# A change to a kernel

A Trainium2 kernel in raw Bass. Each change is traced through the code before it is run; then its result is given, and at the end why.

## The inputs

From the reference program:

~~~python
D_MODEL = 1024
BATCH = 1
SEQ = 512
DEPTH = 1
DEC_BATCH = 8
DEC_SEQ = 8
PAST_LEN = 4096
PAGE_SIZE = 128
D_MIX = D_MODEL
D_POOL = D_MIX // 2
D_CONV = D_MIX - D_POOL
POOL_WINDOWS = (2, 4, 8, 16)
N_POOL_GROUPS = len(POOL_WINDOWS)
POOL_GROUP = D_POOL // N_POOL_GROUPS
POOL_STATE = max(POOL_WINDOWS) - 1
CONV_HEADS = 8
CONV_HEAD_DIM = D_CONV // CONV_HEADS
CONV_W = 3
D_IN = D_POOL + 3 * D_CONV
N_EXPERT_GROUPS = 4
EXPERTS_PER_GROUP = 8
N_EXPERTS = N_EXPERT_GROUPS * EXPERTS_PER_GROUP
TOP_K_IN_GROUP = 2
D_EXPERT = D_MODEL // 2
DEEPNORM_ALPHA = (2.0 * DEPTH) ** 0.25
DEEPNORM_BETA = (8.0 * DEPTH) ** -0.25
LN_EPS = 1e-5
kernel_name = "hymba_pool_shortconv_hiermoe_step"
_drawn_inputs = setup_inputs
def setup_inputs(seed: int = 0) -> dict:
    key = jax.random.key(seed)
    ks = jax.random.split(key, 20)
    f32 = jnp.float32
    nrm = lambda k, shape, s: jax.random.normal(k, shape, f32) * s
    return {
        "x_prompt": nrm(ks[0], (BATCH, SEQ, D_MODEL), 1.0),
        "x_sample": nrm(ks[1], (DEC_BATCH, DEC_SEQ, D_MODEL), 1.0),
        "state_pool": nrm(ks[2], (DEC_BATCH, POOL_STATE, D_POOL), 1.0),
        "state_conv": nrm(ks[3], (DEC_BATCH, CONV_W - 1, D_CONV), 1.0),
        "w_in": nrm(ks[4], (D_MODEL, D_IN), D_MODEL ** -0.5),
        "w_pool_map": nrm(ks[5], (N_POOL_GROUPS, POOL_GROUP, POOL_GROUP), POOL_GROUP ** -0.5),
        "pool_scale": 1.0 + nrm(ks[6], (D_POOL,), 0.02),
        "conv_w": nrm(ks[7], (CONV_W, D_CONV), CONV_W ** -0.5),
        "w_out": nrm(ks[8], (D_MIX, D_MODEL), D_MIX ** -0.5 * DEEPNORM_BETA),
        "ln1_g": 1.0 + nrm(ks[9], (D_MODEL,), 0.02),
        "ln1_b": nrm(ks[10], (D_MODEL,), 0.02),
        "w_group": nrm(ks[11], (D_MODEL, N_EXPERT_GROUPS), D_MODEL ** -0.5),
        "b_group": nrm(ks[12], (N_EXPERT_GROUPS,), 0.01),
        "w_expert": nrm(ks[13], (D_MODEL, N_EXPERTS), D_MODEL ** -0.5),
        "b_expert": nrm(ks[14], (N_EXPERTS,), 0.01),
        "w1": nrm(ks[15], (N_EXPERTS, D_MODEL, D_EXPERT), D_MODEL ** -0.5),
        "w3": nrm(ks[16], (N_EXPERTS, D_MODEL, D_EXPERT), D_MODEL ** -0.5),
        "w2": nrm(ks[17], (N_EXPERTS, D_EXPERT, D_MODEL), D_EXPERT ** -0.5 * DEEPNORM_BETA),
        "ln2_g": 1.0 + nrm(ks[18], (D_MODEL,), 0.02),
        "ln2_b": nrm(ks[19], (D_MODEL,), 0.02),
    }
def setup_inputs(seed=0):
    import zlib
    import numpy as np
    out = dict(_drawn_inputs(seed))
    spreads = {}
    factors = {'pool_scale': 11.355, 'b_group': 8.0, 'b_expert': 22.51, 'ln2_g': 8.368, 'ln2_b': 8.213}
    for name, (base, spread) in spreads.items():
        noise = np.random.default_rng([zlib.crc32(name.encode()), seed]).standard_normal(out[name].shape)
        drawn = base * np.exp(spread * noise) if base else spread * noise
        out[name] = __import__('jax').numpy.asarray(drawn.astype(out[name].dtype))
    for name, factor in factors.items():
        out[name] = (out[name] * factor).astype(out[name].dtype)
    return out
~~~

## The kernel

This version passes the check below. Parts that the changes do not touch are left out, as marked.

~~~python
from contextlib import ExitStack
import concourse.bass as bass
from concourse import mybir
F32 = mybir.dt.float32
F32R = mybir.dt.float32r
BF16 = mybir.dt.bfloat16
I32 = mybir.dt.int32
ALU = mybir.AluOpType
ACT = mybir.ActivationFunctionType
AX = mybir.AxisListType
P = 128
D = 1024
KD = D // P
SEQ = 512
NB, NS = 8, 8
T = SEQ + NB * NS
HALF = T // 2
NT = 5
ROWS = [P, P, P, P, NB * NS]
DP = 512
# ... lines 21 to 28 left out
EG, EPG = 4, 8
E = EG * EPG
NR = EG + E
F = 512
KF = F // P
SLOTS = 64
XTILES = (2 * T) // SLOTS
TILES = E + 1 + XTILES
NQ = (T - 1) // SLOTS
ALPHA = 2.0 ** 0.25
EPS = 1e-5
PAIR = 2 * SLOTS
PAIRS = E // 2
EARLY_BLOCKS = 9
YR, ZR = 4, 4
FAR = 8192.0
BLK = KD * F
FH = F // 2
DH = D // 2
# ... lines 48 to 60 stand in the diff
    loads = []
    for t in range(E + 1):
        loads += [(kind, t) for kind in ("w1", "w3")]
        loads += [("w2", s) for s in ([t - 1] if t < STAGGERED else [t - 1, t] if t == STAGGERED else [t]) if s >= 0]
# ... lines 65 to 79 stand in the diff
MORE = [HOME[n] for n in (-3, -2, -1)]
MORE_LANDED = [16 * HOME.count(b) for b in MORE]
def build(nc, x_prompt, x_sample, state_pool, state_conv, w_in, w_pool_map, pool_scale, conv_w, w_out,
          ln1_g, ln1_b, w_group, b_group, w_expert, b_expert, w1, w3, w2, ln2_g, ln2_b,
          y_prompt, y_sample, pool_prompt, conv_prompt, pool_sample, conv_sample):
    ctx = ExitStack()
    with ctx:
        def sem(name):
            return ctx.enter_context(nc.semaphore(name))
# ... lines 89 to 93 left out
        def at(name, offset, *shape, dt=F32):
            return nc.alloc_sbuf_tensor_at(name, [P, *shape], dt, offset=offset)
# ... lines 96 to 108 left out
        wout_part = [[at("w_out_high0", BLOCKS_AT + 4 * 6 * BLK, KD, DP, dt=F32R),
                      at("w_out_low0", BLOCKS_AT + 4 * 7 * BLK, KD, DP, dt=F32R)],
                     [at("w_out_high1", BLOCKS_AT, KD, DP, dt=F32R),
                      at("w_out_low1", BLOCKS_AT + 4 * 8 * BLK, KD, DP, dt=F32R)]]
        mix_low = at("mix_low", MIX_AT, KD, T, dt=F32R)
        mix_part = [mix_high, mix_low]
        io_flat = at("io", MIX_AT, 6 * D)[:, :]
        hot_first = at("hot_first", HOT_AT, 2, NT, SLOTS)
        silu = at("silu", HOT_AT + 4 * NT * PAIR, FH)[:, :]
        final_row = at("final_row", HOT_AT + 4 * NT * PAIR + 4 * FH, TILES, dt=I32)
        sample_row = at("sample_row", HOT_AT + 4 * NT * PAIR + 4 * FH + 224, TILES, dt=I32)
# ... lines 120 to 124 left out
        def sb(name, shape, dt=F32):
            offset, n = small[0], {F32: 4, I32: 4, BF16: 2}[dt]
            for size in shape[1:]:
                n *= size
            small[0] += (n + 31) // 32 * 32
            return nc.alloc_sbuf_tensor_at(name, shape, dt, offset=offset)
        equal_at = small[0]
# ... lines 132 to 137 stand in the diff
        hT = sb("hT", [P, 2, P])[:, :, :]
        ye_mem = sb("ye", [P, 2, DH])
        ident = sb("ident", [P, P])
        before_at = small[0]
        before = sb("before", [P, P], BF16)
        order = nc.alloc_sbuf_tensor_at("order", [1, E], I32, offset=before_at)
        ones = sb("ones", [P, P], BF16)
        iota = sb("iota", [P, SLOTS])
        slots = sb("slots", [P, SLOTS], BF16)
        rev = sb("rev", [P, EPG])
        edges = sb("edges", [P, NQ])
        tokval = sb("tokval", [P, NT])
# ... lines 150 to 159 left out
        first_row = sb("first_row", [P, TILES], I32)
        slot_gate = sb("slot_gate", [P, TILES])
        slot_first = sb("slot_first", [P, TILES])
        extra = sb("extra", [1, XTILES + 1], I32)
        def block_at(b):
            return tenth[:, :] if b == EARLY_BLOCKS else blocks[:, b, :]
        def in_block(b):
            return block_at(b).rearrange("p (k f) -> p k f", k=KD)
        def out_block(b):
            return block_at(b).rearrange("p (k d) -> p k d", k=KF)
        ye = [ye_mem[:, u, :] for u in range(2)] + [ye_more[:, u, :] for u in range(2)]
        prev = [prev_mem[:, w, :] for w in range(ZR)]
# ... lines 172 to 177 stand in the diff
        area = blocks[:, 5:7, :].rearrange("p a b -> p (a b)")
        vext = [area[:, i * VEXT:(i + 1) * VEXT] for i in range(2)]
        wsum = [area[:, (2 + i) * VEXT:(3 + i) * VEXT] for i in range(2)]
        pooled = area[:, 4 * VEXT:4 * VEXT + T]
        mixT = io_flat[:, 0:2 * NG * T].rearrange("p (j t) -> p j t", j=2 * NG)
        x1T = io_flat[:, NT * D:NT * D + D].rearrange("p (k t) -> p k t", k=KD)
        here = 2 * NG * T
        vtail = io_flat[:, here:here + NG * VTAIL].rearrange("p (j t) -> p j t", j=NG)
        here += NG * VTAIL
        poolT = io_flat[:, here:here + NG * NB * HIST].rearrange("p (j t) -> p j t", j=NG)
        here += NG * NB * HIST
        convT = io_flat[:, here:here + NG * NB * CHIST].rearrange("p (j t) -> p j t", j=NG)
        here += NG * NB * CHIST
        utail = io_flat[:, here:here + NG * UTAIL].rearrange("p (j t) -> p j t", j=NG)
        equal_flat = equal[:, :, :].rearrange("p a c -> p (a c)")
        pool_rows = ln1[:, 0, 0:DP]
        conv_rows = ln1[:, 0, DP:2 * DP]
        chan_rows = ln1[:, 1, 0:DP]
        counts = equal_flat[:, 0:HIST]
        xe = ln1[:, 0, :].rearrange("p (g d) -> p g d", g=2)
        xe_of = [xe, xe_odd[:, :, :]]
        xeT = ln1[:, 1, :].rearrange("p (k s) -> p k s", k=KD)
# ... lines 200 to 228 left out
        pos, quot, base, expert, tile_no, col, later, near, last_one = [take(NT * 2) for _ in range(9)]
        crowded, by_place, moved = take(E), take(E), take(E)
        busiest, found, shift = take(1), take(1), take(1)
# ... lines 232 to 238 stand in the diff
        value_loaded = [sem(f"value_loaded{c}") for c in range(NG)]
        win_loaded = [sem(f"win_loaded{c}") for c in range(1, 4)]
        wout_loaded = [sem(f"wout_loaded{h}") for h in range(2)]
# ... lines 242 to 245 left out
        fills_made = sem("fills_made")
# ... lines 247 to 253 left out
        in_act, in_dve = sem("in_act"), sem("in_dve")
# ... lines 255 to 260 left out
        tail_stored = sem("tail_stored")
        out_done, out_kept = sem("out_done"), sem("out_kept")
        x1_ready, x1_stored = sem("x1_ready"), sem("x1_stored")
# ... lines 264 to 267 left out
        logits_done, logits_kept = sem("logits_done"), sem("logits_kept")
        diff_ready, exp_ready = sem("diff_ready"), sem("exp_ready")
        mask_ready = sem("mask_ready")
# ... lines 271 to 280 stand in the diff
        h_turned, hT_ready = sem("h_turned"), sem("hT_ready")
        y_done, y_kept = sem("y_done"), sem("y_kept")
        y_filled = sem("y_filled")
# ... lines 284 to 299 left out
        block = ctx.enter_context(nc.Block())
        def wait(eng, semaphore, value):
            if not (isinstance(value, int) and value == 0):
# ... lines 303 to 309 left out
        def _(sp):
# ... lines 311 to 328 left out
            sp.dma_start(win_b, win[:, :, 2 * DP:3 * DP]).then_inc(win_loaded[0], 16)
            sp.dma_start(w_router[:, :, 0:EG], w_group.rearrange("(p k) c -> p k c", k=KD)).then_inc(router_loaded, 16)
            sp.dma_start(w_router[:, :, EG:NR], w_expert.rearrange("(p k) c -> p k c", k=KD)).then_inc(router_loaded, 16)
            sp.dma_start(b_router[:, 0:EG], b_group.partition_broadcast(P)).then_inc(router_loaded, 16)
            sp.dma_start(b_router[:, EG:NR], b_expert.partition_broadcast(P)).then_inc(router_loaded, 16)
            sp.wait_ge(rows_kept, 2)
            sp.dma_start(ln1[:, 0, :], ln1_g.partition_broadcast(P)).then_inc(ln1_loaded, 16)
# ... lines 336 to 342 stand in the diff
                    sp.dma_start(in_block(b), src.rearrange("(p c) f -> p c f", c=KD)).then_inc(block_loaded[b], 16)
            def load_out(b, e):
                src = w2[e] if isinstance(e, int) else w2[bass.DynSlice(e, 1)].rearrange("e f d -> (e f) d")
# ... lines 346 to 356 stand in the diff
                p = t if t <= SHARED else t - 1
                if p < EARLY:
                    return p
# ... lines 360 to 362 left out
            def load(n):
                kind, t = LOADS[n]
                if kind == "w3" and t == E:
                    e = expert_of(t)
                    src = w3[bass.DynSlice(e, 1)].rearrange("e d f -> (e d) f").rearrange("(p c) f -> p c f", c=KD)
                    for g, landed in ((0, block_loaded[HOME[n]]), (1, last_in_loaded)):
                        sp.dma_start(in_block(HOME[n])[:, g * KH:(g + 1) * KH, :],
                                     src[:, g * KH:(g + 1) * KH, :]).then_inc(landed, 16)
                elif kind == "w2" and t == E:
                    e = expert_of(t)
                    src = w2[bass.DynSlice(e, 1)].rearrange("e f d -> (e f) d").rearrange("(g p c) d -> p g c d", g=2, c=KF // 2)
                    for g, landed in ((0, block_loaded[HOME[n]]), (1, last_loaded)):
                        sp.dma_start(out_block(HOME[n])[:, 2 * g:2 * g + 2, :], src[:, g, :, :]).then_inc(landed, 16)
                elif kind == "w2":
                    load_out(HOME[n], expert_of(t))
                else:
                    load_in(HOME[n], {"w1": w1, "w3": w3}[kind], expert_of(t))
# ... lines 380 to 382 left out
            sp.dma_start(win_a, win[:, :, 3 * DP:4 * DP]).then_inc(win_loaded[1], 16)
            sp.wait_ge(w_low, 8)
            sp.dma_start(win_b, win[:, :, DP:2 * DP]).then_inc(win_loaded[2], 16)
# ... lines 386 to 390 left out
            load(1)
            load(2)
            sp.wait_ge(in_dve, 8)
            sp.wait_ge(utail_kept, NG)
            sp.wait_ge(tail_stored, 64)
            load(5)
            sp.wait_ge(out_done, NT)
            load(6)
            load(7)
            sp.wait_ge(out_done, 2 * NT)
            load(0)
# ... lines 402 to 420 stand in the diff
            n_more = sp.value_load(extra[0:1, XTILES:XTILES + 1], min_val=1, max_val=XTILES + 1)
            with sp.If(n_more > 1):
                with sp.Fori(1, n_more) as v:
                    sp.wait_ge(y_done, v + E)
                    e = sp.value_load(extra[0:1, bass.DynSlice(v - 1, 1)], min_val=0, max_val=E - 1)
                    load_in(MORE[0], w1, e)
                    load_in(MORE[1], w3, e)
                    load_out(MORE[2], e)
        @block.tensor
        def _(pe):
            x_view = x_tok[:, :, :].rearrange("p j (q k) -> p j k q", k=KD)
            pe.wait_ge(consts_made, 1)
            def turn_x(j):
                r = ROWS[j]
                pe.wait_ge(x_loaded[j], 16)
                for h in range(2):
# ... lines 437 to 439 left out
                    for i in range(4):
                        mm = pe.transpose(ps[:, b, i * r:(i + 1) * r], x_view[0:r, j, 4 * h + i, :], ident[0:r, 0:r])
                    mm.then_inc(x_turned, 1)
            for j in range(3):
                turn_x(j)
            def turn_rows():
                pe.wait_ge(rows_loaded, 80)
                for g in range(NG):
                    mm = pe.transpose(ps[:, 6, g * 120:(g + 1) * 120], pool_rows[0:120, g * P:(g + 1) * P],
                                      ident[0:120, 0:120])
                mm.then_inc(rows_turned, 1)
                for g in range(NG):
                    pe.transpose(ps[:, 7, g * 4:(g + 1) * 4], chan_rows[0:4, g * P:(g + 1) * P], ident[0:4, 0:4])
                    mm = pe.transpose(ps[:, 7, 16 + g * 16:32 + g * 16], conv_rows[0:16, g * P:(g + 1) * P],
                                      ident[0:16, 0:16])
                mm.then_inc(rows_turned, 1)
            def project(c):
# ... lines 457 to 462 left out
                for h in range(2):
# ... lines 464 to 468 left out
                    for i, (a, b) in enumerate(((0, 0), (0, 1), (1, 0))):
                        if a:
                            pe.wait_ge(w_low, c + 1)
                        for k in range(KD):
                            mm = pe.matmul(ps[:, 2 * (c % 2) + h, 0:HALF], w_part[a][:, c % 2, k, :],
                                           xT[b][:, k, h * HALF:(h + 1) * HALF], start=(i == 0 and k == 0),
                                           stop=(i == 2 and k == KD - 1))
                mm.then_inc(in_done, 1)
            def pool_map(g):
# ... lines 478 to 482 left out
                for h in range(2):
                    mm = pe.matmul(ps[:, 6 + h, 0:HALF], w_map[:, g, :], pooled[:, h * HALF:(h + 1) * HALF],
                                   start=True, stop=True)
                mm.then_inc(map_done, 1)
            def turn_tail(tail, n):
                for g in range(NG):
                    pe.transpose(ps[0:n, 4, g * P:(g + 1) * P], tail[:, g, 0:n], ident[:, :])
                    mm = pe.transpose(ps[0:NB * n, 5, g * P:(g + 1) * P], tail[:, g, n:n + NB * n], ident[:, :])
                mm.then_inc(tail_turned, 1)
# ... lines 492 to 511 left out
            def out_project(h, j):
# ... lines 513 to 520 left out
                for k in range(KD):
                    if o == 0:
                        pe.wait_ge(mix_is_low, k + 1)
                    for i, (a, b) in enumerate(((0, 0), (0, 1), (1, 0))):
                        mm = pe.matmul(ps[0:r, o % 4, :], mix_part[a][:, k, j * P:j * P + r],
                                       wout_part[h][b][:, k, :], start=(i == 0 and k == 0),
                                       stop=(i == 2 and k == KD - 1))
                mm.then_inc(out_done, 1)
            def turn_x1(j):
# ... lines 530 to 535 left out
                for k in range(KD):
                    mm = pe.transpose(ps[:, 4 + k // 4, (k % 4) * r:(k % 4 + 1) * r], x_view[0:r, j, k, :],
                                      ident[0:r, 0:r])
                    if k % 4 == 3:
                        mm.then_inc(x1_turned, 1)
# ... lines 541 to 543 left out
            def route(j):
# ... lines 545 to 548 left out
                for k in range(KD):
                    mm = pe.matmul(ps[0:r, 6 + j % 2, 0:NR], x1T[:, k, 0:r], w_router[:, k, :],
                                   start=(k == 0), stop=(k == KD - 1))
                mm.then_inc(logits_done, 1)
# ... lines 553 to 572 left out
            for i in range(NT):
                for j in range(i + 1):
                    r = ROWS[j]
                    mm = pe.matmul(ps[:, 5, i * E:(i + 1) * E], before[0:r, :] if j == i else ones[0:r, :],
                                   mask[0:r, j, :], start=(j == 0), stop=(j == i))
            mm.then_inc(pos_done, 1)
# ... lines 579 to 601 stand in the diff
                pe.wait_ge(xeT_ready, 2 * m)
                v = xe_of[m % 2].rearrange("p g d -> p (g d)").rearrange("p (q c) -> p c q", c=KD)
                for g in range(2):
                    for c in range(KH):
                        mm = pe.transpose(ps[:, BXT[g], c * P:(c + 1) * P], v[:, g * KH + c, :], ident[:, :])
                    mm.then_inc(xe_turned, 1)
            def into_hidden(kind, b, loads, seq, i, halfway=None):
                done, bank = (h1_done, B1) if kind == "w1" else (h_done, B3)
                w = in_block(b)
                wait(pe, silu_ready if kind == "w1" else h_ready, seq)
                pe.wait_ge(block_loaded[b], loads)
                for k in range(KD):
                    if halfway and k == KH:
                        halfway()
                    x = xeT[:, k, i * SLOTS:(i + 1) * SLOTS]
                    for g in range(2):
                        mm = pe.matmul(ps[64 * g:64 * g + 64, bank, 0:FH], x, w[:, k, g * FH:(g + 1) * FH],
                                       start=(k == 0), stop=(k == KD - 1))
                mm.then_inc(done, 1)
            def turn_hidden(seq):
                pe.wait_ge(h_ready, seq + 1)
                wait(pe, hT_ready, seq)
                v = h_rows.rearrange("p (q c) -> p c q", c=2)
                for c in range(2):
                    mm = pe.transpose(ps[:, BHT, c * P:(c + 1) * P], v[:, c, :], ident[:, :])
                mm.then_inc(h_turned, 1)
            def down(b, loads, seq, halfway=None):
                w = out_block(b)
                pe.wait_ge(block_loaded[b], loads)
                wait(pe, y_kept, seq)
                pe.wait_ge(hT_ready, seq + 1)
                for k in range(KF):
                    if halfway and k == KF // 2:
                        halfway()
                    for g in range(2):
                        mm = pe.matmul(ps[64 * g:64 * g + 64, BY, :], hT[:, k % 2, k // 2 * SLOTS:(k // 2 + 1) * SLOTS],
# ... lines 638 to 654 stand in the diff
                if t % 2 == 0:
                    pe.wait_ge(xeT_ready, t + 2)
                into_hidden("w1", *place("w1", t), t, t % 2)
                if t <= STAGGERED:
                    turn_hidden(t - 1)
                into_hidden("w3", *place("w3", t), t, t % 2, last_in_half if t == E else None)
                if t % 2:
                    turn_pair((t + 1) // 2)
                if t <= STAGGERED:
                    down(*place("w2", t - 1), t - 1)
# ... lines 665 to 668 left out
            def extra_tile(v):
                s = E + v
                into_hidden("w1", MORE[0], v * 16 + MORE_LANDED[0], s, 0)
                into_hidden("w3", MORE[1], v * 16 + MORE_LANDED[1], s, 0)
                turn_hidden(s)
                down(MORE[2], v * 16 + MORE_LANDED[2], s)
            def token_table():
                pe.wait_ge(table_rhs_ready, 1)
                for a in range(2 * NT):
                    for g in range(2):
                        mm = pe.matmul(ps[64 * g:64 * g + 64, 7, 0:3 * TILES], hot_col[:, a, :],
                                       slot_val[:, a, :, :].rearrange("p b c -> p (b c)"), start=(a == 0),
                                       stop=(a == 2 * NT - 1))
                mm.then_inc(table_done, 1)
# ... lines 683 to 691 left out
            with pe.If(n_more > 1):
                with pe.Fori(1, n_more) as v:
                    pe.wait_ge(more_fetched, v * 16)
                    pe.wait_ge(xeT_ready, v * 2 + 2 * PAIRS)
                    view = xe.rearrange("p g d -> p (g d)").rearrange("p (q c) -> p c q", c=KD)
                    for g in range(2):
                        for c in range(KH):
                            mm = pe.transpose(ps[:, BXT[g], c * P:(c + 1) * P], view[:, g * KH + c, :], ident[:, :])
                        mm.then_inc(xe_turned, 1)
                    pe.wait_ge(xeT_ready, v * 2 + (2 * PAIRS + 2))
                    extra_tile(v)
        @block.scalar
        def _(act):
            def copy(out, in_, **kw):
                return nc.scalar.activation(out, in_, ACT.Copy, **kw)
# ... lines 707 to 712 left out
            def high_of_w(c):
# ... lines 714 to 720 left out
                copy(w_part[0][:, c % 2, :, :], (win_a, win_b)[part % 2][:, :, g * P:(g + 1) * P]).then_inc(w_high, 1)
# ... lines 722 to 738 left out
            def keep_map(g):
                act.wait_ge(map_done, g + 1)
                nc.scalar.activation(mixT[:, g, 0:HALF], ps[:, 6, 0:HALF], ACT.Identity, scale=chan[:, g, 3:4])
                nc.scalar.activation(mixT[:, g, HALF:T], ps[:, 7, 0:HALF], ACT.Identity,
                                     scale=chan[:, g, 3:4]).then_inc(map_kept, 1)
            def keep_c(g):
# ... lines 745 to 747 left out
                copy(mixT[:, NG + g, HALF:T], ps[:, b + 1, 0:HALF]).then_inc(in_act, 1)
# ... lines 749 to 767 left out
            copy(wsum[1][0:NB * HIST, 0:DP], ps[0:NB * HIST, 5, :]).then_inc(tail_kept, 1)
            act.wait_ge(tail_kept, 1)
            act.dma_start(pool_prompt[0], wsum[0][0:HIST, 0:DP]).then_inc(tail_stored, 16)
            act.dma_start(pool_sample.rearrange("b h c -> (b h) c"), wsum[1][0:NB * HIST, 0:DP]).then_inc(tail_stored, 16)
# ... lines 772 to 774 left out
            def high_of_mix(k):
# ... lines 776 to 779 left out
                copy(mix_high[:, k, :], mixT[:, k, :]).then_inc(mix_is_high, 1)
            def high_of_wout(h):
# ... lines 782 to 784 left out
                copy(wout_part[h][0][:, :, :], (win_a, win_b)[h]).then_inc(wout_is_high, 1)
# ... lines 786 to 797 left out
            copy(equal_flat[0:NB * CHIST, 0:DP], ps[0:NB * CHIST, 5, :]).then_inc(tail_kept, 1)
            act.wait_ge(tail_kept, 2)
            act.dma_start(conv_prompt[0], pooled[0:CHIST, 0:DP]).then_inc(tail_stored, 16)
            act.dma_start(conv_sample.rearrange("b h c -> (b h) c"), equal_flat[0:NB * CHIST, 0:DP]).then_inc(tail_stored, 16)
            high_of_mix(7)
            high_of_wout(1)
            def keep_x1T(j):
                r = ROWS[j]
                for h in range(2):
# ... lines 807 to 809 left out
                    copy(x1T[:, 4 * h:4 * h + 4, 0:r],
                         ps[:, 4 + h, 0:4 * r].rearrange("p (k t) -> p k t", k=4)).then_inc(x1T_ready, 1)
            def deviation(n, r, eps_):
                act.wait_ge(var_ready, n + 1)
                nc.scalar.activation(std[0:r, :], mv[0:r, 1:2], ACT.Sqrt, bias=eps_[0:r, :]).then_inc(std_ready, 1)
# ... lines 815 to 817 left out
            for j in range(NT):
# ... lines 819 to 821 left out
                act.dma_start(x1_dram[j * P:j * P + ROWS[j], :], x_tok[0:ROWS[j], j, :]).then_inc(x1_stored, 16)
# ... lines 823 to 825 left out
            act.wait_ge(diff_ready, 2)
            nc.scalar.activation(top[:, 3, :], top[:, 2, :], ACT.Exp).then_inc(exp_ready, 1)
            def silu_of(seq):
# ... lines 829 to 842 stand in the diff
                    act.wait_ge(xe_turned, 2 * m + g + 1)
# ... lines 844 to 852 stand in the diff
                                                scale=slot_first[64 * i:64 * i + 64, bass.DynSlice(t, 1)])
                last.then_inc(y_filled, 1)
            def y_free(t):
# ... lines 856 to 858 left out
            def spread(t):
                act.wait_ge(var_ready, t + NT)
                nc.scalar.activation(std[:, :], rstd[:, 1, 1:2], ACT.Sqrt, bias=eps[:, 1:2]).then_inc(std_ready, 1)
            def fill(m, i):
# ... lines 863 to 877 stand in the diff
            for t in range(2, E):
                silu_of(t)
                if t == E - 1:
# ... lines 881 to 893 left out
            n_more = act.value_load(extra[0:1, XTILES:XTILES + 1], min_val=1, max_val=XTILES + 1)
            with act.If(n_more > 1):
                with act.Fori(1, n_more) as v:
                    keep_xeT(v + PAIRS)
# ... lines 898 to 904 left out
        def _(pool):
            g = nc.gpsimd
            g.memset(ident[:, :], 0.0).then_inc(fills_made, 1)
            g.memset(before[:, :], 1.0).then_inc(fills_made, 1)
            pool.wait_ge(fills_made, 2)
            g.affine_select(out=ident[:, :], in_=ident[:, :], compare_op=ALU.not_equal, fill=1.0, base=0,
                            pattern=[[-1, P]], channel_multiplier=1).then_inc(consts_made, 1)
            g.affine_select(out=before[:, :], in_=before[:, :], compare_op=ALU.is_gt, fill=0.0, base=0,
                            pattern=[[1, P]], channel_multiplier=-1)
            for i in range(2):
                g.memset(vext[i][:, 0:HIST], 0.0)
            g.iota(counts, [[1, HIST]], base=1, channel_multiplier=0,
                   allow_small_or_imprecise_dtypes=True).then_inc(fills_made, 1)
# ... lines 918 to 921 left out
            g.iota(iota[:, :], [[1, SLOTS]], base=0, channel_multiplier=0, allow_small_or_imprecise_dtypes=True)
            into = slots[:, :].rearrange("p (h e q o) -> p h e q o", h=2, e=8, q=2)
            g.iota(into[:, :, :, :, 0], [[32, 2], [1, 8], [16, 2]], base=0, channel_multiplier=0,
                   allow_small_or_imprecise_dtypes=True)
            g.iota(into[:, :, :, :, 1], [[32, 2], [-1, 8], [16, 2]], base=15, channel_multiplier=0,
# ... lines 927 to 935 stand in the diff
                v = vext[c % 2]
                pool.wait_ge(in_act, c + 1)
                g.tensor_copy(vtail[:, c, 0:HIST], v[:, PV - HIST:PV])
                pool.wait_ge(pooled_ready, c + 1)
# ... lines 940 to 949 left out
            def store_first(u, idx):
                return g.indirect_dma_start(out=first_rows[:, :], out_offset=rows_at(idx), in_=ye[u], in_offset=None,
# ... lines 952 to 961 left out
            def fetch(m):
                pool.wait_ge(xe_turned, 2 * m - 2)
                pool.wait_ge(y_filled, 2 * m - 2)
                rows_of(xe_of[m % 2], pair_row[:, m:m + 1]).then_inc(x_fetched[m % 2], 16)
            def rows_of(x, idx):
                return g.indirect_dma_start(out=x.rearrange("p g d -> p (g d)"), out_offset=None, in_=x1_dram[:, :],
                                            in_offset=rows_at(idx), bounds_check=last_token, oob_is_err=False)
# ... lines 969 to 971 left out
            def load(t):
                w = (t - 1) % ZR
                pool.wait_ge(first_stored[(t - 1) % 2], 16 * ((t - 1) // 2 + 1))
                wait(pool, final_stored[w], 32 * ((t - 1) // ZR))
                load_prev(w, final_row[:, t:t + 1]).then_inc(prev_loaded[w], 16)
# ... lines 977 to 980 left out
                send_sample(w, sample_row[:, t:t + 1]).then_inc(final_stored[w], 16)
            last_row = pool.to_reg(2 * T - 1)
# ... lines 983 to 993 stand in the diff
            store(0)
            pool.wait_ge(prev_cleared, 2)
            for t in range(2, E):
                if t < E - 1:
                    load(t - 1)
                store(t - 1)
                if t == E - 1:
                    load(t - 1)
                if t % 2 == 0 and t // 2 + 2 <= PAIRS:
# ... lines 1003 to 1005 left out
            load(E - 1)
            store(E - 1)
            send(E - 2)
            load(E)
# ... lines 1010 to 1012 left out
            n_more = pool.value_load(extra[0:1, XTILES:XTILES + 1], min_val=1, max_val=XTILES + 1)
            for w in range(ZR):
                pool.wait_ge(final_stored[w], 32 * (E // ZR))
            with pool.If(n_more > 1):
                store(E)
                with pool.Fori(1, n_more) as v:
# ... lines 1019 to 1021 left out
                    g.tensor_copy(row_idx[1][:, 1:2], token_row[:, bass.DynSlice(v + E, 1)]).then_inc(index_ready, 1)
                    pool.wait_ge(index_ready, v * 4)
                    pool.wait_ge(xe_turned, v * 2 + 2 * PAIRS)
                    pool.wait_ge(y_filled, v + E)
                    pool.sem_inc(issued, 1)
                    rows_of(xe, row_idx[1][:, 1:2]).then_inc(more_fetched, 16)
# ... lines 1028 to 1040 left out
        def _(dve):
# ... lines 1042 to 1044 left out
            def settled(ins):
                steps[0] += 1
                ins.then_inc(step, 1)
                dve.wait_ge(step, steps[0])
# ... lines 1049 to 1074 left out
            dve.wait_ge(fills_made, 3)
# ... lines 1076 to 1212 left out
            for k in range(2):
                last = v.tensor_tensor(picked[:, :, k, :].rearrange("p n (g e) -> p n g e", g=EG),
# ... lines 1215 to 1226 left out
            for i in range(2):
                last = v.scalar_tensor_tensor(slot_of[:, i, :], pos_of[:, :, i], 1.0, mask[:, :, i], ALU.add, ALU.mult)
            settled(last)
            settled(v.tensor_scalar(first_slot[:, :], first_slot[:, :], -1.0, None, ALU.add))
            for i in range(2):
                v.tensor_tensor(hot_first[:, i, :, :], slots[:, :].unsqueeze(1).to_broadcast([P, NT, SLOTS]),
                                slot_of[:, i, :].unsqueeze(2).to_broadcast([P, NT, SLOTS]), ALU.is_equal).then_inc(hot_ready, 1)
            settled(v.tensor_tensor(prod, pick, row(iota[:, 0:E], A), ALU.mult))
            settled(v.tensor_reduce(expert, prod, AX.X, ALU.add))
            dve.wait_ge(tail_stored, 64)
# ... lines 1237 to 1274 left out
            v.tensor_tensor(hot_col, row(slots[:, :], A), col.unsqueeze(2).to_broadcast([P, A, SLOTS]), ALU.is_equal)
            settled(v.tensor_tensor(hot_tile, row(iota[:, 0:TILES], A),
                                    tile_no.unsqueeze(2).to_broadcast([P, A, TILES]), ALU.is_equal))
# ... lines 1278 to 1281 left out
            for k in range(2):
                last = v.tensor_tensor(after[:, :, k], seq_no[:, :, k], seq_no[:, :, 1 - k], ALU.is_gt)
            settled(last)
            for k in range(2):
                last = v.tensor_tensor(after[:, :, k], after[:, :, k], tokval[:, :], ALU.mult)
            settled(last)
            for k in range(2):
                v.tensor_tensor(val5[:, :, k, 0, :], hot4[:, :, k, :],
                                tokval[:, :].unsqueeze(2).to_broadcast([P, NT, TILES]), ALU.mult)
                v.tensor_tensor(val5[:, :, k, 2, :], hot4[:, :, k, :],
                                after[:, :, k].unsqueeze(2).to_broadcast([P, NT, TILES]), ALU.mult)
                last = v.tensor_tensor(val5[:, :, k, 1, :], hot4[:, :, k, :],
                                       gates[:, :, k].unsqueeze(2).to_broadcast([P, NT, TILES]), ALU.mult)
            last.then_inc(table_rhs_ready, 1)
# ... lines 1296 to 1301 stand in the diff
                dve.wait_ge(h_done, seq + 1)
                v.scalar_tensor_tensor(h_rows, silu, slot_gate[:, bass.DynSlice(seq, 1)], ps[:, B3, 0:FH],
                                       ALU.mult, ALU.mult).then_inc(h_ready, 1)
# ... lines 1305 to 1307 left out
            def add_y(u, seq):
                dve.wait_ge(y_filled, seq + 1)
                dve.wait_ge(y_done, seq + 1)
                v.tensor_tensor(ye[u], ye[u], ps[:, BY, :], ALU.add).then_inc(y_kept, 1)
            own, other, both_of, gap = mv[:, :], rstd[:, 0, :], rstd[:, 1, :], rstd[:, 2, :]
            def finish(t, u, w, in_order, between=None):
                dve.wait_ge(y_kept, t + 1)
                in_order(v.tensor_tensor(prev[w], prev[w], ye[u], ALU.add))
# ... lines 1316 to 1340 left out
            def last_final():
                u, w = E % YR, (E - 1) % ZR
                dve.wait_ge(prev_loaded[w], 16 * ((E - 1) // ZR + 1))
                dve.wait_ge(y_filled, E + 1)
                settled(v.tensor_tensor(prev[w], prev[w], ye[u], ALU.add))
                dve.wait_ge(y_done, E + 1)
                settled(v.tensor_tensor(prev[w], prev[w], ps[:, BY, :], ALU.add))
                norm2(E, w, settled)
                v.tensor_tensor(ye[u], ye[u], ps[:, BY, :], ALU.add).then_inc(y_kept, 1)
                dve.sem_inc(prev_added, 1)
            products(0)
            swapped(iota[0:1, 0:E], by_place[0:1], moved[0:1])
            v.tensor_copy(order[0:1, :], by_place[0:1]).then_inc(order_ready, 1)
            v.tensor_scalar(slot_first[:, :], again, 0.0, None, ALU.is_equal)
# ... lines 1355 to 1367 stand in the diff
            settled(v.scalar_tensor_tensor(first_row[:, :], none, FAR, line, ALU.mult, ALU.add))
            settled(v.tensor_scalar(none, far, float(2 * SEQ), FAR, ALU.is_lt, ALU.mult))
            settled(v.scalar_tensor_tensor(sample_row[:, :], far, -float(2 * SEQ), none, ALU.add, ALU.add))
            keep_hT(0)
            settled(v.tensor_tensor(over[0:1], upto[0:1].unsqueeze(1).to_broadcast([1, XTILES, E]),
                                    iota[0:1, 0:XTILES].unsqueeze(2).to_broadcast([1, XTILES, E]), ALU.is_le))
            settled(v.tensor_reduce(over_n[0:1], over[0:1], AX.X, ALU.add))
            v.tensor_scalar(extra[0:1, 0:XTILES], over_n[0:1], float(E - 1), None, ALU.min)
            settled(v.tensor_scalar(near[0:1, 0:1], upto[0:1, E - 1:E], found[0:1], 1.0, ALU.subtract, ALU.add))
            settled(v.tensor_copy(extra[0:1, XTILES:XTILES + 1], near[0:1, 0:1]))
            dve.sem_inc(extra_ready, 1)
            dve.sem_inc(table_ready, 1)
# ... lines 1380 to 1399 left out
            with dve.If(n_more > 1):
                with dve.Fori(1, n_more) as i:
# ... lines 1402 to 1405 left out
                    count = [0]
                    def in_order(ins):
                        count[0] += 1
                        ins.then_inc(more_step, 1)
                        dve.wait_ge(more_step, i * 8 + (count[0] - 8))
# ... lines 1411 to 1415 left out
def kernel(**inputs):
# ... lines 1417 to 1421 left out
    for name in _INS:
        a = np.ascontiguousarray(inputs[name])
        arrays[f"in_{name}"] = a
        args.append(nc.dram_tensor(f"in_{name}", a.shape, mybir.dt.from_np(a.dtype), kind="ExternalInput").ap())
    for i, shape in enumerate(_OUTS):
        args.append(nc.dram_tensor(f"out_{i}", shape, F32, kind="ExternalOutput").ap())
# ... lines 1428 to 1430 left out
~~~

## The check

Each version is built for the chip and then run in the instruction-level simulator with its race detector on. The run must end, and the outputs must be finite and agree with the reference within bounds. A version can fail by a data race, a semaphore race, a deadlock, NaN or inf, wrong values, a read of memory that it has not written, or a refusal by the build. The simulator fills memory that was never written with NaN and refuses most reads of bytes that still belong to an earlier tile.

## Change 1, to the kernel above

~~~diff
--- before.py
+++ after.py
@@ -48,13 +48,14 @@
 KH = KD // 2
 B1, B3, BY, BHT = 0, 1, 2, 5
 BX, BXT = (3, 6), (4, 7)
+SECOND = (4, 6)
 BASE = 16512
 X_AT = BASE
 BLOCKS_AT = X_AT + 4 * NT * D
 MIX_AT = BLOCKS_AT + 4 * 9 * BLK
 HOT_AT = MIX_AT + 4 * NT * D
 SMALL_AT = HOT_AT + 4 * D
-EARLY = 4
+EARLY = 5
 SHARED = 8
 STAGGERED = E - 2
 def order_of_loads():
@@ -65,15 +66,9 @@
     return [(kind, t) for kind, t in loads if t != SHARED + 1]
 LOADS = order_of_loads()
 PLACE = {load: n for n, load in enumerate(LOADS)}
-def homes():
-    block, before = [], []
-    for n in range(len(LOADS)):
-        old = None if n < EARLY_BLOCKS or n == 11 else n - EARLY_BLOCKS if n < 11 else n - EARLY_BLOCKS - 1
-        before.append(old)
-        block.append(n if n < EARLY_BLOCKS else EARLY_BLOCKS if old is None else block[old])
-    return block, before
-HOME, BEFORE = homes()
-LANDED = [16 * HOME[:n + 1].count(b) for n, b in enumerate(HOME)]
+ORDERED = PLACE["w1", EARLY]
+HOME = [n % (EARLY_BLOCKS + 1) for n in range(len(LOADS))]
+LANDED = [16 * (n // (EARLY_BLOCKS + 1) + 1) for n in range(len(LOADS))]
 def place(kind, t):
     n = PLACE[kind, SHARED if t == SHARED + 1 else t]
     return HOME[n], LANDED[n]
@@ -132,6 +127,7 @@
         equal = sb("equal", [P, 2 * NT, SLOTS])
         token_row = nc.alloc_sbuf_tensor_at("token_row", [P, TILES], I32, offset=equal_at)
         pair_row = nc.alloc_sbuf_tensor_at("pair_row", [P, PAIRS + 1], I32, offset=equal_at + 224)
+        second_row = nc.alloc_sbuf_tensor_at("second_row", [P, 1], I32, offset=equal_at + 384)
         row_idx = [nc.alloc_sbuf_tensor_at(f"row_idx{j}", [P, 2], I32, offset=equal_at + 320 + 32 * j) for j in range(2)]
         ln1 = sb("ln1", [P, 2, D])
         h_rows = sb("h_rows", [P, FH])[:, :]
@@ -172,6 +168,7 @@
         ye_flat = ye_mem[:, :, :].rearrange("p a b -> p (a b)")
         w_map = ye_flat[:, 0:NG * P].rearrange("p (g e) -> p g e", g=NG)
         w_router = ye_flat[:, DP:DP + KD * NR].rearrange("p (k c) -> p k c", k=KD)
+        far_val = ye_flat[:, 2 * DP - NT:2 * DP]
         b_router = ye_flat[:, DP + KD * NR:DP + KD * NR + NR]
         win_a = blocks[:, 7, :].rearrange("p (k c) -> p k c", k=KD)
         win_b = blocks[:, 8, :].rearrange("p (k c) -> p k c", k=KD)
@@ -232,7 +229,7 @@
         hot_col = io_flat[:, 0:640].rearrange("p (a c) -> p a c", a=10)
         hot_tile = io_flat[:, 640:640 + 10 * TILES].rearrange("p (a c) -> p a c", a=10)
         slot_val = io_flat[:, 1152:1152 + 30 * TILES].rearrange("p (a b c) -> p a b c", a=10, b=3)
-        over = io_flat[:, 2688:2688 + XTILES * E].rearrange("p (a e) -> p a e", a=XTILES)
+        over = io_flat[:, 0:XTILES * E].rearrange("p (a e) -> p a e", a=XTILES)
         over_n = take(XTILES)
         ps = ctx.enter_context(nc.psum_tensor("ps", [P, 8, 512], F32))
         x_loaded = [sem(f"x_loaded{j}") for j in range(NT)]
@@ -271,10 +268,12 @@
         pos_done, count_done = sem("pos_done"), sem("count_done")
         table_rhs_ready = sem("table_rhs_ready")
         table_done, table_ready = sem("table_done"), sem("table_ready")
+        second_indexed, second_row_ready = sem("second_indexed"), sem("second_row_ready")
+        second_fetched, pairs_ready = sem("second_fetched"), sem("pairs_ready")
         extra_ready, order_ready = sem("extra_ready"), sem("order_ready")
         block_loaded = [sem(f"block_loaded{b}") for b in range(EARLY_BLOCKS + 1)]
         hot_ready = sem("hot_ready")
-        fetched, xe_kept = sem("fetched"), sem("xe_kept")
+        fetched = sem("fetched")
         xe_turned, xeT_ready = sem("xe_turned"), sem("xeT_ready")
         h1_done = sem("h1_done")
         h_done, silu_ready, h_ready = sem("h_done"), sem("silu_ready"), sem("h_ready")
@@ -336,7 +335,7 @@
             sp.dma_start(ln1[:, 1, :], ln1_b.partition_broadcast(P)).then_inc(ln1_loaded, 16)
             def load_in(b, w, e):
                 src = w[e] if isinstance(e, int) else w[bass.DynSlice(e, 1)].rearrange("e d f -> (e d) f")
-                if isinstance(e, int) and e < 2:
+                if isinstance(e, int) and e == 0:
                     sp.dma_start(in_block(b).rearrange("p (g c) f -> p g c f", g=2),
                                  src.rearrange("(g p c) f -> p g c f", g=2, c=KH)).then_inc(block_loaded[b], 16)
                 else:
@@ -346,11 +345,11 @@
                 sp.dma_start(out_block(b).rearrange("p (g c) d -> p g c d", g=2),
                              src.rearrange("(g p c) d -> p g c d", g=2, c=KF // 2)).then_inc(block_loaded[b], 16)
             def block_free(n):
-                if BEFORE[n] is None:
-                    sp.wait_ge(fetched, 2)
+                if n == EARLY_BLOCKS:
+                    sp.wait_ge(fetched, 1)
                     sp.wait_ge(x1_stored, 16 * NT)
                     return
-                kind, t = LOADS[BEFORE[n]]
+                kind, t = LOADS[n - EARLY_BLOCKS - 1]
                 sp.wait_ge({"w1": h1_done, "w3": h_done, "w2": y_done}[kind], t + 2 if t == SHARED else t + 1)
             chosen = {}
             def expert_of(t):
@@ -402,19 +401,16 @@
             load(3)
             load(4)
             load(8)
-            for n in range(EARLY_BLOCKS, EARLY_BLOCKS + 2):
+            for n in range(EARLY_BLOCKS, ORDERED):
                 block_free(n)
                 load(n)
             sp.wait_ge(order_ready, 1)
-            for n in range(EARLY_BLOCKS + 2, EARLY_BLOCKS + 4):
-                block_free(n)
-                load(n)
             sp.wait_ge(table_ready, 1)
             for g in range(2):
                 half = slice(g * DH, (g + 1) * DH)
                 sp.dma_start(ln2[64 * g:64 * g + 64, 0, :], ln2_g[half].partition_broadcast(SLOTS)).then_inc(ln2_loaded, 16)
                 sp.dma_start(ln2[64 * g:64 * g + 64, 1, :], ln2_b[half].partition_broadcast(SLOTS)).then_inc(ln2_loaded, 16)
-            for n in range(EARLY_BLOCKS + 4, len(LOADS)):
+            for n in range(ORDERED, len(LOADS)):
                 block_free(n)
                 load(n)
             sp.wait_ge(extra_ready, 1)
@@ -579,23 +575,32 @@
             for j in range(NT):
                 mm = pe.matmul(ps[:, 6, 0:E], ones[0:ROWS[j], :], mask[0:ROWS[j], j, :], start=(j == 0), stop=(j == NT - 1))
             mm.then_inc(count_done, 1)
-            def fetch_first(i, before_last=None):
-                pe.wait_ge(hot_ready, i + 1)
-                if i:
-                    pe.wait_ge(xe_kept, i)
-                    pe.wait_ge(y_filled, i)
+            def fetch_first():
+                pe.wait_ge(hot_ready, 1)
                 for j in range(NT):
-                    if before_last and j == NT - 1:
-                        before_last()
+                    if j == 2:
+                        pe.wait_ge(hot_ready, 2)
+                        for i in range(NT):
+                            mm = pe.matmul(ps[64:P, BY, 0:1], hot_first[:, 1, i, :], far_val[:, i:i + 1],
+                                           start=(i == 0), stop=(i == NT - 1))
+                        mm.then_inc(second_indexed, 1)
                     for g in range(2):
-                        mm = pe.matmul(ps[64 * g:64 * g + 64, BX[0], :], hot_first[:, i, j, :],
+                        mm = pe.matmul(ps[64 * g:64 * g + 64, BX[0], :], hot_first[:, 0, j, :],
                                        x_tok[:, j, g * DH:(g + 1) * DH], start=(j == 0), stop=(j == NT - 1))
                 mm.then_inc(fetched, 1)
-            def turn_first(i):
-                pe.wait_ge(xe_kept, i + 1)
-                v = xe[:, 0, :].rearrange("p (q c) -> p c q", c=KH)
+            def turn_first():
+                pe.wait_ge(y_filled, 1)
+                v = ye[0].rearrange("p (q c) -> p c q", c=KH)
                 for c in range(KH):
                     mm = pe.transpose(ps[:, BXT[0], c * P:(c + 1) * P], v[:, c, :], ident[:, :])
+                mm.then_inc(xe_turned, 1)
+            def turn_second():
+                pe.wait_ge(second_fetched, 16)
+                pe.wait_ge(xeT_ready, 1)
+                v = xe.rearrange("p g d -> p (g d)").rearrange("p (q c) -> p c q", c=KD)
+                for g in range(2):
+                    for c in range(KH):
+                        mm = pe.transpose(ps[:, SECOND[g], c * P:(c + 1) * P], v[:, g * KH + c, :], ident[:, :])
                 mm.then_inc(xe_turned, 1)
             def turn_pair(m):
                 pe.wait_ge(x_fetched[m % 2], 16 * ((m + 1) // 2))
@@ -638,17 +643,19 @@
                                        w[:, k, g * DH:(g + 1) * DH], start=(k == 0), stop=(k == KF - 1))
                 mm.then_inc(y_done, 1)
             def first_tiles():
-                fetch_first(0)
-                turn_first(0)
+                fetch_first()
+                turn_first()
                 pe.wait_ge(xeT_ready, 1)
                 into_hidden("w1", *place("w1", 0), 0, 0)
                 into_hidden("w3", *place("w3", 0), 0, 0)
+                pe.wait_ge(table_rhs_ready, 1)
+                turn_second()
                 token_table()
-                fetch_first(1, lambda: turn_hidden(0))
-                down(*place("w2", 0), 0, lambda: turn_first(1))
                 pe.wait_ge(xeT_ready, 2)
                 into_hidden("w1", *place("w1", 1), 1, 1)
+                turn_hidden(0)
                 into_hidden("w3", *place("w3", 1), 1, 1)
+                down(*place("w2", 0), 0)
                 pe.wait_ge(table_ready, 1)
                 turn_pair(1)
             def tile(t):
@@ -829,14 +836,22 @@
                 wait(act, h_ready, seq)
                 act.wait_ge(h1_done, seq + 1)
                 nc.scalar.activation(silu, ps[:, B1, 0:FH], ACT.Silu).then_inc(silu_ready, 1)
-            def keep_xe_first(i):
-                act.wait_ge(fetched, i + 1)
-                copy(xe[:, 0, :], ps[:, BX[0], :]).then_inc(xe_kept, 1)
-            def keep_xeT_first(i):
-                act.wait_ge(xe_turned, i + 1)
+            def keep_second_row():
+                act.wait_ge(tail_stored, 64)
+                copy(second_row[0:SLOTS, :], tokval[0:SLOTS, 0:1], scale=0.0, bias=FAR).then_inc(second_row_ready, 1)
+                act.wait_ge(second_indexed, 1)
+                copy(second_row[64:P, :], ps[64:P, BY, 0:1], bias=FAR).then_inc(second_row_ready, 1)
+            def keep_xeT_first():
+                act.wait_ge(xe_turned, 1)
                 for h in range(2):
-                    last = copy(xeT[:, h * KH:(h + 1) * KH, i * SLOTS:(i + 1) * SLOTS],
+                    last = copy(xeT[:, h * KH:(h + 1) * KH, 0:SLOTS],
                                 ps[:, BXT[0], :].rearrange("p (c g s) -> p c g s", c=KH, g=2)[:, :, h, :])
+                last.then_inc(xeT_ready, 1)
+            def keep_xeT_second():
+                act.wait_ge(xe_turned, 2)
+                for g in range(2):
+                    last = copy(xeT[:, g * KH:(g + 1) * KH, SLOTS:PAIR],
+                                ps[:, SECOND[g], :].rearrange("p (c s) -> p c s", c=KH)[:, :, SLOTS:PAIR])
                 last.then_inc(xeT_ready, 1)
             def keep_xeT(m):
                 for g in range(2):
@@ -844,9 +859,8 @@
                     copy(xeT[:, g * KH:(g + 1) * KH, :],
                          ps[:, BXT[g], :].rearrange("p (c s) -> p c s", c=KH)).then_inc(xeT_ready, 1)
             def fill_first():
+                act.wait_ge(fetched, 1)
                 copy(ye[0], ps[:, BX[0], :]).then_inc(y_filled, 1)
-            def fill_second():
-                nc.scalar.activation(ye[1], ps[:, BX[0], :], ACT.Identity, scale=slot_first[:, 1:2]).then_inc(y_filled, 1)
             def fill_y(u, x, i, t):
                 for g in range(2):
                     last = nc.scalar.activation(ye[u][64 * g:64 * g + 64, :], x[64 * i:64 * i + 64, g, :], ACT.Identity,
@@ -863,15 +877,14 @@
                 act.wait_ge(x_fetched[m % 2], 16 * ((m + 1) // 2))
                 y_free(2 * m + i)
                 fill_y((2 * m + i) % YR, xe_of[m % 2], i, 2 * m + i)
-            keep_xe_first(0)
+            keep_second_row()
             fill_first()
-            keep_xeT_first(0)
+            keep_xeT_first()
             silu_of(0)
-            keep_xe_first(1)
-            keep_xeT_first(1)
+            keep_xeT_second()
             silu_of(1)
             act.wait_ge(table_ready, 1)
-            fill_second()
+            fill_y(1, xe, 1, 1)
             keep_xeT(1)
             fill(1, 0)
             fill(1, 1)
@@ -927,9 +940,12 @@
                    allow_small_or_imprecise_dtypes=True)
             g.iota(rev[:, :], [[-1, EPG]], base=EPG, channel_multiplier=0, allow_small_or_imprecise_dtypes=True)
             g.iota(edges[:, :], [[SLOTS, NQ]], base=SLOTS, channel_multiplier=0, allow_small_or_imprecise_dtypes=True)
+            g.iota(far_val, [[P, NT]], base=-int(FAR), channel_multiplier=1, allow_small_or_imprecise_dtypes=True)
             g.iota(tokval[:, :], [[P, NT]], base=1, channel_multiplier=1,
                    allow_small_or_imprecise_dtypes=True).then_inc(fills_made, 1)
             pool.wait_ge(fills_made, 4)
+            g.memset(far_val[64:P, NT - 1:NT], 0.0).then_inc(fills_made, 1)
+            pool.wait_ge(fills_made, 5)
             g.memset(tokval[64:P, NT - 1:NT], 0.0).then_inc(consts_made, 1)
             pool.wait_ge(consts_made, 2)
             for c in range(NG):
@@ -983,11 +999,15 @@
             last_prompt_row = pool.to_reg(2 * SEQ - 1)
             last_sample_row = pool.to_reg(2 * NB * NS - 1)
             last_token = pool.to_reg(T - 1)
-            pool.wait_ge(table_ready, 1)
+            pool.wait_ge(second_row_ready, 2)
+            pool.wait_ge(x1_stored, 16 * NT)
+            rows_of(xe, second_row[:, :]).then_inc(second_fetched, 16)
+            pool.wait_ge(table_done, 1)
             g.memset(xe_odd[:, :, :], 0.0).then_inc(prev_cleared, 1)
             pool.wait_ge(prev_cleared, 1)
-            pool.wait_ge(x1_stored, 16 * NT)
+            pool.wait_ge(pairs_ready, 2)
             fetch(1)
+            pool.wait_ge(table_ready, 1)
             g.memset(prev_mem[:, :, :], 0.0).then_inc(prev_cleared, 1)
             fetch(2)
             pool.wait_ge(first_cleared, 16 * NT)
@@ -1296,6 +1316,12 @@
             dve.wait_ge(table_done, 1)
             token, again = ps[:, 7, 0:TILES], ps[:, 7, 2 * TILES:3 * TILES]
             none, line, far = [past_cnt.rearrange("p e q -> p (e q)")[:, i * TILES:(i + 1) * TILES] for i in range(3)]
+            settled(v.tensor_scalar(none, token, 0.0, FAR, ALU.is_equal, ALU.mult))
+            settled(v.scalar_tensor_tensor(none, token, -1.0, none, ALU.add, ALU.add))
+            for i in range(2):
+                half = slice(64 * i, 64 * i + 64)
+                v.tensor_copy(pair_row[half, :], none[half, i:i + 2 * PAIRS + 1:2]).then_inc(pairs_ready, 1)
+            v.tensor_copy(token_row[:, :], none)
             settled(v.tensor_copy(slot_gate[:, :], ps[:, 7, TILES:2 * TILES]))
             def products(seq):
                 dve.wait_ge(silu_ready, seq + 1)
@@ -1355,13 +1381,6 @@
             v.tensor_copy(line, token)
             settled(v.tensor_scalar(far, again, 2.0, row_shift[:, :], ALU.mult, ALU.add))
             settled(v.scalar_tensor_tensor(far, slot_first[:, :], FAR, far, ALU.mult, ALU.add))
-            settled(v.tensor_scalar(none, line, 0.0, FAR, ALU.is_equal, ALU.mult))
-            settled(v.scalar_tensor_tensor(none, line, -1.0, none, ALU.add, ALU.add))
-            v.tensor_copy(token_row[:, :], none)
-            for i in range(2):
-                half = slice(64 * i, 64 * i + 64)
-                last = v.tensor_copy(pair_row[half, :], none[half, i:i + 2 * PAIRS + 1:2])
-            settled(last)
             settled(v.tensor_tensor(none, line, again, ALU.is_equal))
             v.tensor_copy(final_row[:, :], far)
             settled(v.tensor_scalar(line, line, 2.0, row_shift[:, :], ALU.mult, ALU.add))
~~~

### Trace

1. The diff, in order.
 - Constants: `SECOND = (4, 6)`, `EARLY = 5`.
 - Weight ring: `HOME = n % 10`, `LANDED = 16 * (n // 10 + 1)`, `ORDERED = PLACE["w1", 5]`.
 - `second_row`: one int32 column at `equal_at + 384`.
 - `far_val`: the last 5 floats of `ye_flat`.
 - `over`: moves to `io_flat[:, 0:576]`.
 - Semaphores: `second_indexed`, `second_row_ready`, `second_fetched`, `pairs_ready` come; `xe_kept` goes.
 - SP: permuted weight layout for expert 0 only; block 9 waits `fetched` 1; loads 9 to 13 run before `order_ready`.
 - PE: one matmul gather (tile 0, bank 3), an index matmul in bank 2, `turn_second` into banks 4 and 6; `first_tiles` reordered.
 - ACT: `keep_second_row`, `keep_xeT_second`, `fill_y(1, xe, 1, 1)`.
 - Pool: `far_val` iota and memset, an indirect gather into `xe`, earlier `xe_odd` memset and `fetch(1)`.
 - DVE: `pair_row` and `token_row` computed right after `table_done`.

2. Ring numbering. The loads start w1_0, w3_0, w1_1, w3_1, w2_0, w1_2, w3_2, w2_1, w1_3, w3_3, w2_2, w1_4, w3_4, w2_3, w1_5, so `ORDERED` = 14. Loads 9 to 13 name experts 2 to 4, and `if p < EARLY: return p` gives integers. There are 99 - 3 = 96 loads. Load 10 waits w1_0 (`h1_done` 1), 11 waits `h_done` 1, 12 `h1_done` 2, 13 `h_done` 2. In the middle, w1_8 is load 23, so load 33 waits `h1_done` 10, the second use by tile 9. Loads 93 to 95 live in blocks 3, 4, 5; each has had 10 loads, so `MORE_LANDED` is 160 and the extra loop's `v * 16 + 160` agrees. The split last loads add 16 to `block_loaded` and the rest elsewhere. Each reload follows the last use, so no wait is met by a later load. The ring closes.

3. Does SP's new wait on `h_done` 2 before `order_ready` deadlock? Tile 1 needs w1_1 and w3_1 (loads 2, 3) and `xeT_ready` 2. PE then needs `h_ready` 1 from DVE's `products(0)`, which follows `table_done` and needs tile 0 only. `keep_hT(0)` needs `turn_hidden(0)`, which PE issues after w1_1 and before its `table_ready` wait. DVE raises `table_ready` after that. No link leads back to SP's later loads.

4. Tile 1's gather chain: PE `second_indexed` -> ACT `second_row_ready` 2 -> Pool DMA `second_fetched` 16 -> PE `turn_second` -> ACT `xeT_ready` 2. PE gives `second_indexed` before waiting on any of it, and `hot_ready` 2 comes from DVE unconditionally. ACT's order is `keep_second_row`, `fill_first`, `keep_xeT_first`, `silu_of(0)`, `keep_xeT_second`; PE's order supplies them in that sequence. No cycle.

5. Index value. `far_val` holds p + 128i - 8192. Its last column is zeroed for p >= 64, after `fills_made` 4 puts the iota behind it; the new count is 5 and is waited on. A filled slot sums to token - 8192, an empty one to 0; `bias=FAR` gives the token or 8192, exact in fp32. Rows 0 to 63 get 0 * tokval + 8192. `bounds_check=last_token` drops 8192. Both ACT writes are Copy with immediate scale and bias. PE reads `far_val` after Pool's later tail copies have fed the earlier phases, and ye[1] is filled only after `table_ready`.

6. Are skipped rows of `xe` unwritten? `xe` is `ln1[:, 0, :]`, which SP filled with `ln1_g` on all 128 partitions, so `turn_second` reads finite bytes. Norm 1 has finished with it, because Pool waits `x1_stored` 80. Empty slots have gate 0, and `first_row`/`final_row` send them to FAR. Finite garbage in ye[1] is dropped.

7. Weight layout against activations. Tile 0 still turns halves with c = 4, d = 512h + 4q + c, matching the `(g p c)` load for e == 0. Tile 1 turns full rows, d = 8q + k, matching `(p c)` with c = KD, now used for e = 1 in both w1 and w3. `keep_xeT_second` takes columns 64 to 127 of each 128-column transpose, the slots of rows 64 to 127. Correct.

8. PSUM. Bank 2: the index group's `start` touches only quadrants 2 and 3 of bank 2, while the open gather group is in bank 3; the Trainium skill's PSUM page gives the clearing region as one bank times the written quadrants, so the gather's sum is safe. `down(0)` comes after `xeT_ready` 2, after ACT's read. Bank 4: `turn_second` waits `xeT_ready` 1. Bank 6: DVE's count reads precede `table_rhs_ready`, which PE waits for. Bank 7: `turn_pair(1)` waits `table_ready`, after DVE's reads of `token`. No pair collides.

9. Tile 0 through ye[0]: `fill_first` waits `fetched` 1, `turn_first` waits `y_filled` 1, and DVE adds to ye[0] after `y_done` 1. The region held `w_map`, dead by then. Block 9 waits the only remaining `x_tok` gather and the x1 stores. `fetch(2)` still sees `xe_turned` 2 and `y_filled` 2; that holds back overwriting `xe` until `fill_y(1, xe, 1, 1)` has read it.

10. Early `pair_row`. Each DVE instruction has at most one PSUM input; `none` is settled before the copies; 17 columns each (0 to 32, 1 to 33). `pairs_ready` 2 covers both halves before `fetch(1)`. `none` is rewritten later on the same queue, after settled steps. `line` is still copied from `token`.

11. Early `xe_odd` memset. Old `over` ended at float 3264 of `io_flat` and is read by DVE before `table_ready`; its move to 0..575 lands on `hot_col`, dead after `table_done`. `prev_mem` is cleared only after `table_ready`. The address of `xe_odd` and the scratch behind `take` are in left-out lines; nothing printed shows an overlap.

12. `second_row` shares bytes with `equal`. The conv_sample store reads them, hence ACT's `tail_stored` 64. `pair_row` ends at byte 292 and `row_idx[1]` at 360, so neither reaches 384. Does DVE write `equal` between its own `tail_stored` wait and `table_done`, unordered with ACT? Those lines are left out. A write over float 96 there would race; no printed line makes one.

13. Weighing: order, values, banks and counts all close on printed lines. The riskiest new access is ACT's write of `second_row` inside `equal`; `act.wait_ge(tail_stored, 64)` closes its known reader, leaving the unseen DVE scratch use as a residual data-race risk. The early `xe_odd` memset ranks next. The forecast is a pass.

Verdict before the run: it passes the check (chance of passing: 69 in 100).

### Result

The version passed the check. It also gave the right result on a Trainium2 chip.

## Why change 1 passed

A near version failed with a data race:

~~~text
RaceCondition: Serialization hazard (Pool instruction with Q7 core 0 writing SBUF partitions 64-79 then Pool instruction with Q7 core 4 writing SBUF partitions 64-79): the earlier instruction is Pool instruction #25 and engine Pool is only synchronized with Pool instructions through #24 when the current instruction issues; two Q7 cores both reading, or both writing, the same 16 SBUF partitions at the same time can corrupt data and hang the Pool engine (seen on trn2 hardware). Make the Pool engine wait for the earlier instruction's completion before it issues the current one.
Earlier instruction:
I-4751 :  PL Memset out=[dt.float32@ye_80_set+66559:[[1024, 64], [1, 1]]] mode=Const constant=0 
[cut]
~~~

From that version to this one:

~~~diff
--- before.py
+++ after.py
@@ -945,6 +945,7 @@
                    allow_small_or_imprecise_dtypes=True).then_inc(fills_made, 1)
             pool.wait_ge(fills_made, 4)
+            g.memset(far_val[64:P, NT - 1:NT], 0.0).then_inc(fills_made, 1)
+            pool.wait_ge(fills_made, 5)
             g.memset(tokval[64:P, NT - 1:NT], 0.0).then_inc(consts_made, 1)
-            g.memset(far_val[64:P, NT - 1:NT], 0.0)
             pool.wait_ge(consts_made, 2)
             for c in range(NG):
~~~

The easiest place to break is the one-column clear `g.memset(far_val[64:P, NT - 1:NT], 0.0)`. Its operand starts at partition 64, so Q7 core 0 writes partitions 64-79. In a Pool instruction starting at partition 0, core 4 has those partitions.

The near version put this memset after the `tokval` memset and gave it no increment. `pool.wait_ge(consts_made, 2)` then covered only the `tokval` memset. The message says this: Memset #25, Pool synchronized only through #24, core 0 against core 4 on partitions 64-79. Its offset 66559 is 64 * 1024 + 1023, the last `far_val` column of `ye`. The later instruction is cut; likely it is the first full-height `g.tensor_copy(vtail[:, c, 0:HIST], ...)`.

Here the memset comes first, carries `.then_inc(fills_made, 1)`, and `pool.wait_ge(fills_made, 5)` waits for it. The counts are `ident`, `before`, `counts`, the `tokval` iota, then this memset. The `tokval` memset follows and is covered by `consts_made` 2. The earlier start-0 iotas are held off by `fills_made` 4.

The deciding rule comes from the message: Pool must wait for the earlier instruction before another core reads the same 16 partitions that it reads, or writes the same 16 partitions that it writes. The Trainium skill's GPSIMD page agrees that consecutive Pool instructions are no barrier between cores. The near version on a chip: not run.

The trace in hindsight. Step 5 met the deciding line: "the new count is 5 and is waited on". It used that wait only for the column's value and never asked which Q7 core writes partitions 64-79, so the real risk was closed by the right line but not named; step 13 ranked `second_row` riskiest instead. The recounts hold: `ORDERED` 14, 96 loads, 160 for `MORE_LANDED`, 17 columns of `pair_row`, old `over` end 3264. Steps 11 and 12 rested on left-out lines, for the address of `xe_odd` and for DVE's use of `equal`. The simulator pass reports no race on either, and the chip gave the right result, though one correct chip run does not prove the order.

To carry over. When a change adds a Pool compute instruction whose operand starts off partition 0, check that Pool waits for that instruction's completion before a Pool instruction with another start partition reads the same 16 partitions that it reads, or writes the same 16 partitions that it writes.
